# A change to a kernel

A Trainium2 kernel in raw Bass. Each change is traced through the code before it is run; then its result is given, and at the end why.

## The inputs

From the reference program:

~~~python
D_MODEL = 1024
BATCH = 1
SEQ = 256
DEPTH = 1
MIX_WIDTH = D_MODEL
PLE_DIM = 256
DA_WIDTH = MIX_WIDTH // 2
DA_HEADS = 4
DA_V_DIM = DA_WIDTH // DA_HEADS
DA_HEAD_DIM = DA_V_DIM // 2
ROT_DIM = DA_HEAD_DIM // 4
ROPE_THETA = 500000.0
Q_BLOCK = 128
HG_WIDTH = MIX_WIDTH - DA_WIDTH
HG_HEADS = 4
HG_KEY_DIM = HG_WIDTH // HG_HEADS
HG_VAL_DIM = HG_WIDTH // HG_HEADS
CHUNK = 64
D_FF = 2816
CONV_WIDTH = 3
EPS = 1e-6
IN_SPLIT_SIZES = (
    DA_HEADS * 2 * DA_HEAD_DIM,
    DA_HEADS * 2 * DA_HEAD_DIM,
    DA_HEADS * DA_V_DIM,
    HG_HEADS * HG_KEY_DIM,
    HG_HEADS * HG_KEY_DIM,
    HG_HEADS * HG_KEY_DIM,
    HG_HEADS * HG_VAL_DIM,
    HG_HEADS * HG_VAL_DIM,
)
IN_COLS = sum(IN_SPLIT_SIZES)
IN_SPLIT_POINTS = tuple(int(c) for c in np.cumsum(IN_SPLIT_SIZES)[:-1])
HEAD_DIM = 64
FOX_HEADS = 8
DSA_HEADS = 8
IDX_HEADS = 8
IDX_DIM = 32
TOPK_MAX = 256
ROPE_FRACTION = 4
N_SUBLAYERS = 3
NORM_EPS = 1e-6
FOX_WIDTH = FOX_HEADS * HEAD_DIM
def setup_inputs(seed=0):
    out = dict(first_inputs(seed))
    for name, value in second_inputs(seed + 1).items():
        if name != "x":
            out[name + "_2"] = value
    return out
def setup_inputs(seed=0):
    import zlib
    import numpy as np
    out = dict(_drawn_inputs(seed))
    spreads = {}
    factors = {'lam_q1': 8.0,
     'lam_k2': 2.871,
     'hg_lb_gamma': 3.599,
     'hg_norm_g': 2.838,
     'ffn_conv_b': 5.91,
     'norm_ple_g': 7.328,
     'ada_b_2': 3.561,
     'norm_g_2': 4.03,
     'fox_f_bias_2': 64.0,
     'fox_qk_g_2': 8.0,
     'dsa_qk_g_2': 8.0}
    for name, (base, spread) in spreads.items():
        noise = np.random.default_rng([zlib.crc32(name.encode()), seed]).standard_normal(out[name].shape)
        drawn = base * np.exp(spread * noise) if base else spread * noise
        out[name] = jnp.asarray(drawn.astype(out[name].dtype))
    for name, factor in factors.items():
        out[name] = (out[name] * factor).astype(out[name].dtype)
    return out
~~~

## The kernel

This version passes the check below. Parts that the changes do not touch are left out, as marked.

~~~python
from contextlib import ExitStack
import numpy as np
import concourse.bass as bass
from concourse import mybir
ALU = mybir.AluOpType
ACT = mybir.ActivationFunctionType
F32 = mybir.dt.float32
F32R = mybir.dt.float32r
I32 = mybir.dt.int32
AXX = mybir.AxisListType.X
P = 128
S = 256
TT = S // P
D = 1024
KT = D // P
FF = 2816
FSTEP = FF // 256
ADA_UNITS = FSTEP
ADA_TAIL = (9 * D - 256 * FSTEP - 512 * FSTEP) // 256
MOD_AT = [0, 2 * FSTEP, 6 * FSTEP, 9 * KT]
X_IN, X_OUT1, X_FFN1, X_PGATE, X_FINAL, X_FFN2, X_OUT2, X_END = 0, 2, 6, 14, 18, 26, 34, 50
# ... lines 22 to 27 left out
IN1, OUT1, FFN1, PLE, PGATE = 0, 16, 20, 53, 54
# ... lines 29 to 52 left out
LEVELS = [128, 64, 32, 16, 8, 4, 2]
CONST = [("ident", 128), ("rotA", 128), ("rotI", 128), ("mean64", 128), ("causal", 256),
         ("admit", 256), ("levels", 128 * (len(LEVELS) - 1)), ("freq", 2)]
CONST_AT, CONST_N = offsets(CONST)
def constants():
# ... lines 58 to 63 left out
    for name, period, half in (("rotA", 64, 8), ("rotI", 32, 4)):
# ... lines 65 to 84 left out
def two_blocks(nc, A, out):
    with ExitStack() as ctx:
# ... lines 87 to 91 left out
        def sem(name):
            if name not in sems:
                sems[name] = ctx.enter_context(nc.semaphore(name))
            return sems[name]
# ... lines 96 to 98 left out
        adacc = sb("adacc", [512])
# ... lines 100 to 102 left out
        oh = sb("oh", [KT, S], F32R)
        ol = sb("ol", [KT, S], F32R)
# ... lines 105 to 107 left out
        trig = sb("trig", [3, 2, S])
# ... lines 109 to 123 left out
        scr = sb("scr", [SCR])
# ... lines 125 to 140 left out
        psX = ps("psX", [4, 512])
        psW = psX[:, 0:3, :]
        psS = psX[:, 3, :]
# ... lines 144 to 148 left out
        rotA, rotI, mean64 = cst("rotA"), cst("rotI"), cst("mean64")
# ... lines 150 to 173 left out
        qT, kT = take(4, S), take(4, S)
        dvt, hvt = take(TT, 512), take(TT, 512)
        hqT, gT = take(4, S), take(4, S)
        lf = take(8, S)
        kin = nb
        E = take(8, TT, 129)
        qk = [take(2, 1024) for _ in range(2)]
        AT = lf.rearrange("p (t h) s -> p t h s", t=TT)
        at_qk = [q.rearrange("p a b -> p (a b)") for q in qk]
        da_p = [at_qk[0][:, 512 * i:512 * i + 512].rearrange("p (m k) -> p m k", m=2) for i in range(2)]
        da_w = [at_qk[0][:, 1024 + 512 * i:1536 + 512 * i].rearrange("p (k q) -> p k q", k=2)
                for i in range(2)]
        da_d = [at_qk[1][:, 256 * i:256 * i + 256].rearrange("p (m q) -> p m q", m=2) for i in range(2)]
        da_s = at_qk[1][:, 512:640]
        rot1 = at_qk[1][:, 1024:1536]
        hn_sq = at_qk[0].rearrange("p (h s) -> p h s", h=8)[:, 0:4]
        hn_rt = at_qk[0].rearrange("p (h s) -> p h s", h=8)[:, 4:8]
        hn_of = at_qk[1].rearrange("p (h s) -> p h s", h=8)[:, 0:4]
        take = region()
        f_t, f_g, f_a = take(2, S), take(2, S), take(2, S)
        f_s = take(2, 512)
        adar = [take(2048) for _ in range(2)]
        nb2 = take(KT, S)
        take = region()
        fqT, fkT, dqT = take(4, S), take(4, S), take(4, S)
        fvt = take(TT, 512)
        dkT, ikT, iqT = take(S), take(S), take(2, S)
# ... lines 201 to 220 left out
        def _(sp):
            def load(b, srcs, i=0):
                if b >= RING:
                    sp.wait_ge(sem("lo_ready"), b - 2 + 3 * i)
                for n, (dst, src) in enumerate(srcs):
                    sp.dma_start(dst, src).then_inc(sem(f"raw{b % 3}"), 16)
            def cols(b, w, c0):
                return [(kview(raw[b % 3], KT), chunk_src(w, c0))]
            def rows2(b, w, r0):
                rows = slice(r0, r0 + 256) if isinstance(r0, int) else bass.ds(r0, 256)
                return [(kview(raw[b % 3], 2), w[rows, :].rearrange("(k p) n -> p k n", p=P))]
            def coldyn(b, w, c0):
                if isinstance(c0, int):
# ... lines 234 to 252 left out
            for table, at, dst in ((ROWS_A, COL_A, rowsA), (ROWS_B, COL_B, rowsB)):
                for name, cnt in table:
                    if name in rows:
                        sp.dma_start(dst[at[name]:at[name] + cnt, :], rows[name]).then_inc(small_load, 16)
# ... lines 257 to 271 left out
            for j in range(4):
                load(OUT1 + j, cols(OUT1 + j, A["w_out"][0], 256 * j))
            adaw = A["ada_w_2"][0].rearrange("(k p) n -> p k n", p=P)
            def ada(u, tile, r=0, cols=256, k0=0, ks=KT):
                if not (isinstance(u, int) and u == 0):
                    sp.wait_ge(sem(f"ada{r}_used"), u)
                c0 = P * tile
                c = slice(c0, c0 + cols) if isinstance(c0, int) else bass.ds(c0, cols)
                sp.dma_start(kview(adar[r], ks), adaw[:, k0:k0 + ks, c]).then_inc(sem(f"ada{r}_loaded"), 16)
# ... lines 281 to 286 left out
            def ffn(b, w1, w3, w2, piece, peel):
                load(b, cols(b, w1, 0))
                load(b + 1, cols(b + 1, w3, 0))
                if peel > 1:
                    sp.wait_ge(sem("x_ready"), X_OUT2 + 1)
# ... lines 292 to 314 left out
            sp.wait_ge(sem("x_ready"), X_OUT1 + 1)
# ... lines 316 to 339 left out
            ffn(FFN3, *(A[f"ffn2_{w}_2"][0] for w in ("w1", "w3", "w2")), tail, ADA_TAIL)
# ... lines 341 to 350 left out
        def _(act):
            a_ = nc.scalar
            def hi(b, i=0):
                if isinstance(i, int) and b + 3 * i >= CHUNKS:
                    return
                act.wait_ge(sem(f"raw{b % 3}"), raw_count(b, i))
                if b >= RING:
                    act.wait_ge(sem("wt_used"), b - 2 + 3 * i)
                a_.copy(whi[b % 3][:, :], raw[b % 3][:, :]).then_inc(sem("hi_ready"), 1)
            def norm(m, need, shift, meanwhile=None):
                for k in range(KT):
                    act.wait_ge(sem("x_ready"), need(k))
# ... lines 363 to 377 left out
                act.wait_ge(sem("lev_diff"), n + 1)
                a_.activation(qk[n % 2], qk[n % 2], ACT.Exp).then_inc(sem("lev_exp"), 1)
# ... lines 380 to 385 left out
            norm(0, lambda k: 2, lambda k: zero, lambda: (hi(0), hi(1)))
            act.wait_ge(sem("p_tr"), 1)
            a_.copy(pTh[:, :, :], psW[:, 2, :].rearrange("p (k s) -> p k s", k=2)).then_inc(sem("p_hi"), 1)
            def log_f(heads):
                act.wait_ge(sem("in1_read_act"), 4)
# ... lines 391 to 395 left out
            for j, (what, c0) in enumerate(IN1_COLS):
                hi(IN1 + j + 2)
                bank = psW[:, j % 3, :]
# ... lines 399 to 402 left out
                act.wait_ge(sem("wt_used"), IN1 + j + 1)
                if what in ("zf", "zb"):
                    d = (4 if what == "zb" else 0) + half
                    a_.activation(lf[:, d:d + 2, :], two, ACT.Sigmoid).then_inc(sem("sg_ready"), 1)
                    a_.activation(kin[:, d:d + 2, :], two, ACT.Sigmoid, scale=-1.0).then_inc(sem("in1_read_act"), 1)
                elif what == "g":
                    a_.activation(gT[:, half:half + 2, :], two, ACT.Sigmoid).then_inc(sem("gsig_ready"), 1)
                elif what == "hv":
                    a_.copy(hvt[:, :, (j % 2) * 256:(j % 2) * 256 + 256], two).then_inc(sem("in1_read_act"), 1)
                elif what in ("dq", "dk"):
                    a_.copy((qT if what == "dq" else kT)[:, half:half + 2, :], two).then_inc(sem("in1_read_act"), 1)
                elif what == "dv":
                    a_.copy(dvt[:, :, (j % 2) * 256:(j % 2) * 256 + 256], two).then_inc(sem("in1_read_act"), 1)
                if j == 5:
                    act.wait_ge(sem("reduced"), 1)
                    a_.activation(trig[:, :, 1, :], red, ACT.Sin).then_inc(sem("act_set"), 1)
                    a_.activation(kr, red, ACT.Abs).then_inc(sem("act_set"), 1)
                    act.wait_ge(sem("act_set"), 2)
                    a_.activation(trig[:, :, 0, :], kr, ACT.Sin, bias=halfpi, scale=-1.0).then_inc(sem("act_set"), 1)
# ... lines 422 to 429 left out
            def head_norm(tag, src, step, o_ready, per_half):
                for half in range(2):
                    act.wait_ge(sem(o_ready), per_half * (half + 1))
                    a_.activation(hn_sq[:, 2 * half:2 * half + 2, :], src(half), ACT.Square).then_inc(sem(f"{tag}_sq"), 1)
                for half in range(2):
                    act.wait_ge(sem(f"{tag}_mean"), half + 1)
                    a_.activation(hn_rt[:, 2 * half:2 * half + 2, :], psA[:, half, :].rearrange("p (a s) -> p a s", a=2),
                                  ACT.Sqrt, bias=eps).then_inc(sem(f"{tag}_root"), 1)
                for half in range(2):
                    act.wait_ge(sem(f"{tag}_of"), half + 1)
# ... lines 440 to 445 stand in the diff
                if n >= 2:
                    act.wait_ge(sem("da_pt"), n - 1)
                for m in range(2):
                    a_.activation(da_p[n % 2][:, m, :], psX[:, 2 * (n % 2) + m, 0:256], ACT.Exp,
                                  bias=da_s[:, 16 + 2 * n + m:17 + 2 * n + m], scale=0.125,
                                  accum_out=da_s[:, 32 + 2 * n + m:33 + 2 * n + m]).then_inc(sem("da_exp"), 1)
                act.wait_ge(sem("da_pt"), n + 1)
                if h >= 2:
                    act.wait_ge(sem("da_oh"), h - 1)
# ... lines 455 to 461 stand in the diff
                    if f == 0:
                        act.wait_ge(sem("conv_ready"), i + 1)
                    else:
                        act.wait_ge(sem("wt_used"), b + 3 * i + (1 if isinstance(i, int) and i == 0 else 0))
                    a_.activation(f_g, f_t if f == 0 else psW[:, 0, :].rearrange("p (a s) -> p a s", a=2),
                                  ACT.Gelu if f == 0 else ACT.Silu).then_inc(sem("ge_ready"), 1)
                def hidden_hi(i, q=0):
                    act.wait_ge(sem("actf_ready"), FSTEP * f + i + 1)
                    a_.copy(oh[:, q:q + 2, :], f_a).then_inc(sem("fhi_ready"), 1)
                def step(i):
                    hi(b + 5, i)
                    act.wait_ge(sem("actf_ready"), FSTEP * f + i + 1)
                    gate(i + 1)
                    if isinstance(i, int):
                        hidden_hi(i + 1, 2)
                        hi(b + 6, i)
                        hi(b + 7, i)
                        return
                    hi(b + 6, i)
                    hi(b + 7, i)
                    act.wait_ge(sem("wt_used"), b + 5 + 3 * i)
                    hidden_hi(i + 1)
                hi(b + 2)
# ... lines 485 to 487 left out
                hi(b + 3)
                hi(b + 4)
# ... lines 490 to 493 left out
            norm(1, lambda k: X_OUT1 + k // 2 + 1, lambda k: zero)
# ... lines 495 to 497 left out
            hi(PLE + 2)
            for j in range(4):
                hi(PGATE + j + 2)
                act.wait_ge(sem("wt_used"), PGATE + j + 1)
                if j >= 2:
                    act.wait_ge(sem("x_ready"), X_PGATE + j - 1)
                a_.activation(f_s[:, j % 2, :], psW[:, j % 3, :], ACT.Sigmoid).then_inc(sem("pg_sig"), 1)
# ... lines 505 to 508 left out
            def head_rms(n, width, post=None):
# ... lines 510 to 512 left out
                a_.activation(m_rt[:, 0:width], psS[:, 0:width], ACT.Sqrt, bias=eps).then_inc(sem("m_root"), 1)
            for j, (what, c0) in enumerate(IN2_COLS[:GB]):
                hi(IN2 + j + 2)
                if j - 1 in NORM_AT:
                    head_rms(NORM_AT.index(j - 1), 256 if IN2_COLS[j - 1][0] == "misc" else 512)
                act.wait_ge(sem("wt_used"), IN2 + j + 1)
                bank = psW[:, j % 3, :]
# ... lines 520 to 543 left out
            def softmax_heads(tag, base):
# ... lines 545 to 557 left out
                for c in range(2):
                    act.wait_ge(sem(f"{tag}_pv"), 4 * c + 4)
                    dst = slice(4 * base + 2 * c, 4 * base + 2 * c + 2)
                    a_.copy(oh[:, dst, :], psA[:, 2 + c, :].rearrange("p (a s) -> p a s", a=2)).then_inc(sem(f"{tag}_ohi"), 1)
# ... lines 562 to 570 left out
            for c in range(4):
                hi(IN2 + GB + c + 2)
                act.wait_ge(sem("wt_used"), IN2 + GB + c + 1)
                a_.copy(gbS[:, 2 * c:2 * c + 2, :], psX[:, c, :].rearrange("p (a s) -> p a s", a=2)).then_inc(sem("gb_read"), 1)
# ... lines 575 to 578 left out
            for c in range(2):
                hi(BRANCH + 2 * c + 2)
                hi(BRANCH + 2 * c + 3)
# ... lines 582 to 585 left out
            for j in range(4):
                hi(OUT2 + j + 2)
# ... lines 588 to 595 left out
        def _(dve):
            v_ = nc.vector
            chain = [0, 0, 0]
            def link(ins):
                chain[0] += 1
                ins.then_inc(sem("dve_link"), 1)
                dve.wait_ge(sem("dve_link"), chain[0] + chain[1] * chain[2])
            def lo(b, i=0):
                if isinstance(i, int) and b + 3 * i >= CHUNKS:
                    return
                dve.wait_ge(sem("hi_ready"), b + 1 + 3 * i)
                v_.tensor_tensor(wlo[b % 3][:, :], raw[b % 3][:, :], whi[b % 3][:, :].bitcast(F32),
                                 ALU.subtract).then_inc(sem("lo_ready"), 1)
            def modulation(pieces, c0, c1):
                dve.wait_ge(sem("ada_sum"), pieces)
                link(v_.tensor_tensor(modT[:, c0:c1], psS[:, 256 + c0:256 + c1], colB("ada_b", c0, c1 - c0), ALU.add))
            def gains(s):
                link(v_.scalar_tensor_tensor(gain2[:, 8 * s:8 * s + 8], modT[:, 24 * s + 8:24 * s + 16], 1.0,
                                             colB("norm_g", 8 * s, 8), ALU.add, ALU.mult))
            def norm(m, gain, shift):
                dve.wait_ge(sem("root_ready"), m + 1)
                if m == 3:
# ... lines 618 to 620 left out
                    v_.scalar_tensor_tensor(f_t[:, 0, :], f_g[:, 0, :], eps, psW[:, 1, 0:S],
                                            ALU.mult, ALU.add).then_inc(sem("both_ready"), 1)
# ... lines 623 to 629 left out
                def low(k):
                    dve.wait_ge(sem("hhi_ready"), KT * m + k + 1)
                    v_.scalar_tensor_tensor(hl[:, k, :], nb[:, k, :], shift(k), hh[:, k, :].bitcast(F32),
                                            ALU.add, ALU.subtract).then_inc(sem("hlo_ready"), 1)
# ... lines 634 to 651 left out
            v_.tensor_copy(xT[:, 0:4, :], accv[:, 0:4, :]).then_inc(sem("x_ready"), 1)
            dve.wait_ge(sem("x_copy"), 1)
            dve.wait_ge(sem("cols_ready"), 1)
            v_.tensor_scalar(subg, colA("subln"), 1.0 - LAMBDA_INIT, None, ALU.mult).then_inc(sem("x_ready"), 1)
# ... lines 656 to 664 left out
            link(v_.tensor_tensor(mx, ge[:, :, 0, :], ge[:, :, 1, :], ALU.add))
# ... lines 666 to 668 left out
            v_.tensor_scalar(omlb, lb, -1.0, 1.0, ALU.mult, ALU.add).then_inc(sem("lb_ready"), 1)
            lo(0)
            lo(1)
            norm(0, lambda k: colA("norm_mix", k), lambda k: zero)
            dve.wait_ge(sem("p_hi"), 1)
            v_.tensor_tensor(pTl[:, :, :], psW[:, 2, :].rearrange("p (k s) -> p k s", k=2), pTh[:, :, :].bitcast(F32),
                             ALU.subtract).then_inc(sem("p_lo"), 1)
            def angles(part):
# ... lines 677 to 688 left out
                elif part == 1:
                    link(v_.tensor_scalar(kr, ang, float(1 / (2 * np.pi)), magic, ALU.mult, ALU.add))
                    link(v_.tensor_scalar(kr, kr, -magic, None, ALU.add))
                elif part == 2:
                    link(v_.scalar_tensor_tensor(red, kr, -c1, ang, ALU.mult, ALU.add))
                    link(v_.scalar_tensor_tensor(red, kr, -c2, red, ALU.mult, ALU.add))
                else:
                    link(v_.scalar_tensor_tensor(red, kr, -c3, red, ALU.mult, ALU.add))
# ... lines 697 to 704 left out
            def diffs(n):
                if n >= 2:
                    dve.wait_ge(sem("lev_mm"), n - 1)
                if n == 0:
                    Q, K = qk_of(n)
                    tot_b = Eb[:, :, 0, 128:129].broadcast_to([P, 4, P])
                    tot_f = Ef[:, :, 0, 128:129].broadcast_to([P, 4, P])
# ... lines 712 to 714 left out
                    v_.tensor_copy(K[:, :, 1, :], Eb[:, :, 1, 0:128]).then_inc(sem("lev_diff"), 1)
# ... lines 716 to 723 left out
                for r in range(1):
                    mf = f0[:, :, :, H:H + 1].broadcast_to([P, 8, nb_, H])
                    mb = b0[:, :, :, H:H + 1].broadcast_to([P, 8, nb_, H])
# ... lines 727 to 729 left out
                    v_.tensor_tensor(k[:, :, :, H:B], b0[:, :, :, H:B], mb, ALU.subtract).then_inc(sem("lev_diff"), 1)
            def scaled(n):
                dve.wait_ge(sem("lev_exp"), n + 1)
# ... lines 733 to 747 left out
            def place(n):
                dve.wait_ge(sem("lev_mm"), n + 1)
                for t in range(TT):
                    src = psA[:, 2 * (n % 2) + t, :].rearrange("p (h s) -> p h s", h=4)
                    if n == 0:
                        dst = AT[:, t, :, P * (1 - t):P * (1 - t) + P]
                    else:
                        dst = AT[:, t, :, P * t:P * t + P]
                    if n <= 1:
                        ins = v_.tensor_copy(dst, src)
                    else:
# ... lines 759 to 762 left out
                        m = m.bitcast(I32).unsqueeze(1).broadcast_to([P, 4, P])
                        ins = v_.copy_predicated(dst, m, src)
                ins.then_inc(sem("lev_placed"), 1)
                dve.wait_ge(sem("lev_placed"), n + 1)
            nlev = len(LEVELS) + 2
            def level(n):
                if n + 1 < nlev - 1:
                    diffs(n + 1)
                if n < nlev - 1:
                    scaled(n)
                else:
                    dve.wait_ge(sem("lev_mm"), n - 1)
                    v_.tensor_tensor(qk[n % 2][:, 1, :], kin[:, 0:4].rearrange("p h s -> p (h s)"),
                                     kin[:, 4:8].rearrange("p h s -> p (h s)"), ALU.add).then_inc(sem("lev_qk"), 1)
                if n >= 1:
                    place(n - 1)
            for j, (what, c0) in enumerate(IN1_COLS):
                lo(IN1 + j + 2)
                half = (j % 2) * 2
                two = psW[:, j % 3, :].rearrange("p (a s) -> p a s", a=2)
# ... lines 783 to 787 left out
                elif what == "hq":
                    dve.wait_ge(sem("wt_used"), IN1 + j + 1)
                    v_.tensor_copy(hqT[:, half:half + 2, :], two).then_inc(sem("in1_read_dve"), 1)
                if j == 4:
                    for i in range(2):
                        v_.tensor_tensor_reduce(lamp[:, i, :], lamr[:, 2 * i, :], lamr[:, 2 * i + 1, :], 1.0, 0.0,
                                                ALU.mult, ALU.add, lamt[:, i:i + 1]).then_inc(sem("lam_ready"), 1)
                if j == 5:
                    dve.wait_ge(sem("in1_read_act"), 4)
# ... lines 797 to 799 left out
                if j in (7, 8):
# ... lines 801 to 804 left out
                    for d in range(4 * (j - 7), 4 * (j - 7) + 4):
                        dve.wait_ge(sem("lf_ready"), d + 1)
                        for t in range(TT):
                            ins = v_.tensor_tensor_scan(E[:, d, t, 1:129], ones[:, :], lf[:, d, P * t:P * t + P], 0.0,
                                                        ALU.mult, ALU.add)
                if j == 8:
                    link(ins)
                    dve.wait_ge(sem("lam_exp"), 1)
                    v_.scalar_tensor_tensor(nlam, lamt[:, 3:4], -LAMBDA_INIT, lamt[:, 2:3], ALU.add,
                                            ALU.subtract).then_inc(sem("setup_done"), 1)
                if j == 9:
# ... lines 816 to 823 stand in the diff
                    hs = slice(2 * half, 2 * half + 2)
                    dve.wait_ge(sem(f"{tag}_root"), half + 1)
                    link(v_.reciprocal(hn_rt[:, hs, :], hn_rt[:, hs, :]))
                    ins = v_.scalar_tensor_tensor(hn_of[:, hs, :], src(half), gain, hn_rt[:, hs, :], ALU.mult, ALU.mult)
                    if silu:
                        link(ins)
                        ins = v_.tensor_tensor(hn_of[:, hs, :], hn_of[:, hs, :], gT[:, hs, :], ALU.mult)
                    ins.then_inc(sem(f"{tag}_of"), 1)
                for half in range(2):
                    dve.wait_ge(sem(f"{tag}_ohi"), half + 1)
# ... lines 834 to 859 stand in the diff
                link(v_.tensor_reduce(da_s[:, 2 * n:2 * n + 2], sc, AXX, ALU.max))
                v_.tensor_scalar(da_s[:, 16 + 2 * n:18 + 2 * n], da_s[:, 2 * n:2 * n + 2], -0.125, None,
                                 ALU.mult).then_inc(sem("da_max"), 1)
                dve.wait_ge(sem("da_exp"), 2 * n + 2)
                link(v_.reciprocal(da_s[:, 48 + 2 * n:50 + 2 * n], da_s[:, 32 + 2 * n:34 + 2 * n]))
                if n >= 2:
                    dve.wait_ge(sem("da_pt"), n - 1)
                v_.tensor_scalar(da_d[n % 2][:, 0, :], ident, da_s[:, 48 + 2 * n:49 + 2 * n], None, ALU.mult)
                v_.tensor_scalar(da_d[n % 2][:, 1, :], ident, da_s[:, 49 + 2 * n:50 + 2 * n], nlam, ALU.mult,
# ... lines 869 to 875 stand in the diff
            gatep = psW[:, 0, :].rearrange("p (a s) -> p a s", a=2)
            upp = psW[:, 1, :].rearrange("p (a s) -> p a s", a=2)
            def conv(f, nb_, i, first):
                dve.wait_ge(sem("wt_used"), nb_ + 1 + 3 * i)
                if first:
                    dve.wait_ge(sem("ge_ready"), FSTEP * f + i + first)
                for t in range(2):
                    def tap(j):
                        if isinstance(i, int):
# ... lines 885 to 887 left out
                    link(v_.tensor_scalar(ft, gatep[:, t, :], tap(1), tap(3), ALU.mult, ALU.add))
                    link(v_.scalar_tensor_tensor(ft[:, 1:S], gatep[:, t, 0:S - 1], tap(0), ft[:, 1:S], ALU.mult, ALU.add))
                    ins = v_.scalar_tensor_tensor(ft[:, 0:S - 1], gatep[:, t, 1:S], tap(2), ft[:, 0:S - 1], ALU.mult, ALU.add)
                ins.then_inc(sem("conv_ready"), 1)
            def ada_piece(u, r=0, ks=KT, group=None):
# ... lines 893 to 895 left out
                elif isinstance(u, int) and u == 0:
# ... lines 897 to 899 left out
                w, acc = kview(adar[r], ks), adacc[:, 0:2048 // ks]
                for k in range(ks):
# ... lines 902 to 904 left out
                    else:
                        ins = v_.scalar_tensor_tensor(acc, w[:, k, :], c, acc, ALU.mult, ALU.add)
                    if k < ks - 1:
                        link(ins)
                ins.then_inc(sem(f"ada{r}_used"), 1)
            def hidden(f, nb_, i, first):
                dve.wait_ge(sem("wt_used"), nb_ + 1 + 3 * i)
# ... lines 912 to 915 left out
            def hidden_lo(f, i, first, q=0):
                dve.wait_ge(sem("fhi_ready"), FSTEP * f + 1 + i + first)
                dve.wait_ge(sem("actf_ready"), FSTEP * f + 1 + i + first)
                v_.tensor_tensor(ol[:, q:q + 2, :], f_a, oh[:, q:q + 2, :].bitcast(F32), ALU.subtract).then_inc(sem("flo_ready"), 1)
            def piece(f, i, part):
# ... lines 921 to 924 left out
                if f == 2 and part and isinstance(i, int) and i + 1 < ADA_TAIL:
                    ada_piece(i + 1 + 2 * FSTEP)
            def step(f, b, i):
                last = isinstance(i, int) and i == FSTEP - 2
                if f == 0:
                    conv(f, b + 2, i, 1)
                lo(b + 5, i)
# ... lines 932 to 936 left out
                lo(b + 6, i)
                if not last:
                    piece(f, i, 1)
                lo(b + 7, i)
                if not last:
                    hidden_lo(f, i, 1)
            def ffn(b, f, gate):
                lo(b + 2)
# ... lines 945 to 947 left out
                lo(b + 3)
                hidden(f, b + 1, 0, 0)
                piece(f, -1, 1)
                lo(b + 4)
                hidden_lo(f, 0, 0)
                peel = ADA_TAIL - 1 if f == 2 else 0
# ... lines 954 to 963 left out
                if f:
                    modulation((f + 1) * FSTEP if f == 1 else 2 * FSTEP + ADA_TAIL, MOD_AT[f], MOD_AT[f + 1])
                    g = modT[:, 48 * f - 32:48 * f - 24]
                    link(v_.tensor_scalar(g, g, 0.5, None, ALU.mult))
                for k in range(KT):
                    if k % 2 == 0:
                        dve.wait_ge(sem("acc_done"), 3 * f + k // 2 + 1) if k < 6 else dve.wait_ge(sem("wt_used"), b + 33)
                    if gate is None:
                        ins = v_.tensor_tensor(xT[:, k, :], xT[:, k, :], accv[:, k, :], ALU.add)
                    else:
                        ins = v_.scalar_tensor_tensor(xT[:, k, :], accv[:, k, :], gate(k), xT[:, k, :], ALU.mult, ALU.add)
                    ins.then_inc(sem("x_ready"), 1)
# ... lines 976 to 978 left out
            lo(PLE + 2)
            for j in range(4):
                lo(PGATE + j + 2)
                dve.wait_ge(sem("pg_sig"), j + 1)
                dve.wait_ge(sem("wt_used"), PLE + 1)
# ... lines 984 to 986 left out
                v_.tensor_tensor(xT[:, v, :], xT[:, v, :], sg, ALU.add).then_inc(sem("x_ready"), 1)
            norm(3, lambda k: f_s[:, 0, k:k + 1], lambda k: modT[:, k:k + 1])
            link(v_.reciprocal(rstd[:, :], rootv[:, :]))
            for k in range(KT):
                v_.scalar_tensor_tensor(xT[:, k, :], xT[:, k, :], colA("final", k), rstd[:, :],
                                        ALU.mult, ALU.mult).then_inc(sem("x_ready"), 1)
# ... lines 993 to 996 left out
            def normed(n):
# ... lines 998 to 1002 left out
                dst = {"fq": fqT, "fk": fkT, "dq": dqT}.get(what)
                dst = dkT if dst is None else dst[:, 2 * (n % 2):2 * (n % 2) + 2, :].rearrange("p a s -> p (a s)")
                v_.scalar_tensor_tensor(dst, psW[:, NORM_AT[n] % 3, 0:w], gain, m_rt[:, 0:w], ALU.mult, ALU.mult).then_inc(sem("in2_read_dve"), 1)
            for j, (what, c0) in enumerate(IN2_COLS[:GB]):
                lo(IN2 + j + 2)
                if j - 1 in NORM_AT:
                    normed(NORM_AT.index(j - 1))
                if (what, c0) == ("misc", 1):
                    dve.wait_ge(sem("wt_used"), IN2 + j + 1)
                    v_.tensor_scalar(lgs[0][0:8, :], psA[0:8, 0, 0:S], ffb, None, ALU.add).then_inc(sem("ff_x"), 1)
# ... lines 1013 to 1017 left out
            link(v_.tensor_tensor_scan(Fc[0:8, :], one[0:8, :].broadcast_to([8, S]), lgs[2][0:8, :], 0.0, ALU.mult, ALU.add))
            v_.tensor_copy(Fc[64:72, :], Fc[0:8, :]).then_inc(sem("F_ready"), 1)
            def rotate_pairs(n):
                if n >= 5:
                    return
                x, table = ((dqT[:, 0:2, :], 1), (dqT[:, 2:4, :], 1), (iqT, 2), (dkT, 1), (ikT, 2))[n]
# ... lines 1024 to 1028 left out
                rotary(x, x, r, table, 2 if two else 1,
                       m_xn.rearrange("p (a s) -> p a s", a=2) if two else m_xn[:, 0:S]).then_inc(sem("rot2_done"), 1)
            def softmax_heads(tag, bias0, bias1, between=None):
                for h in range(8):
# ... lines 1033 to 1035 left out
                    bank = psW[:, h % 3, :]
                    for qt in range(2):
# ... lines 1038 to 1040 left out
                        link(v_.tensor_tensor_reduce(v, s, b, 1.0, -3e38, ALU.add, ALU.max, m_s[:, c:c + 1]))
# ... lines 1042 to 1049 left out
            def out_lo(tag, base):
                for c in range(2):
                    dve.wait_ge(sem(f"{tag}_ohi"), c + 1)
                    dst = slice(4 * base + 2 * c, 4 * base + 2 * c + 2)
                    v_.tensor_tensor(ol[:, dst, :], psA[:, 2 + c, :].rearrange("p (a s) -> p a s", a=2),
                                     oh[:, dst, :].bitcast(F32), ALU.subtract).then_inc(sem(f"{tag}_olo"), 1)
# ... lines 1056 to 1060 left out
            for qt in range(2):
# ... lines 1062 to 1064 left out
                for h in range(8):
# ... lines 1066 to 1068 left out
                    else:
                        ins = v_.scalar_tensor_tensor(sc, r, iwt[:, qt, h:h + 1], sc, ALU.mult, ALU.add)
# ... lines 1071 to 1075 left out
                link(v_.tensor_tensor(d, d, cst("admit")[:, P:2 * P], ALU.add))
# ... lines 1077 to 1081 left out
                lo(IN2 + GB + 2 + qt)
            lo(BRANCH)
            lo(BRANCH + 1)
            softmax_heads("dsa", sc0, sc1)
            out_lo("dsa", 1)
            for c in range(2):
                lo(BRANCH + 2 * c + 2)
                lo(BRANCH + 2 * c + 3)
                dve.wait_ge(sem("wt_used"), BRANCH + 2 * c + 2)
                for t in range(2):
# ... lines 1092 to 1094 left out
                    ya, yb = ((psX if c else psA)[:, i + t, :].rearrange("p (a s) -> p a s", a=2) for i in (0, 2))
# ... lines 1096 to 1101 left out
                    v_.tensor_tensor(mg, ga, gb, ALU.add).then_inc(sem("mg_ready"), 1)
# ... lines 1103 to 1106 left out
            for j in range(4):
                lo(OUT2 + j + 2)
                dve.wait_ge(sem("wt_used"), OUT2 + j + 1)
                for t in range(2):
                    k = 2 * j + t
                    v_.scalar_tensor_tensor(xT[:, k, :], psA[:, j, 256 * t:256 * t + 256], modT[:, 40 + k:41 + k],
                                            xT[:, k, :], ALU.mult, ALU.add).then_inc(sem("x_ready"), 1)
# ... lines 1114 to 1116 left out
        def _(pe):
            def have(b, i=0):
                pe.wait_ge(sem("lo_ready"), b + 1 + 3 * i)
            def mm3(dst, ws, w, xh, xl, start, stop):
                wh, wl = (w(kview(b, ws[1])) for b in (whi[ws[0] % 3], wlo[ws[0] % 3]))
                pe.matmul(dst, wh, xh, start=start, stop=False, skip_group_check=True)
                pe.matmul(dst, wh, xl, start=False, stop=False, skip_group_check=True)
                return pe.matmul(dst, wl, xh, start=False, stop=stop, skip_group_check=True)
            def mm3t(dst, ws, w, xh, xl, start, stop):
                wh, wl = (w(kview(b, ws[1])) for b in (whi[ws[0] % 3], wlo[ws[0] % 3]))
                pe.matmul(dst, xh, wh, start=start, stop=False, skip_group_check=True)
                pe.matmul(dst, xh, wl, start=False, stop=False, skip_group_check=True)
                return pe.matmul(dst, xl, wh, start=False, stop=stop, skip_group_check=True)
            def gemm(b, bank, xh, xl, i=0, first=None, merged=False):
                have(b, i)
                order = [(t, k) for t in range(2) for k in range(KT)]
                if first is not None or merged:
                    order = [(t, k) for k in range(KT) for t in range(2)]
                for t, k in order:
                    if first is not None and t == 0:
                        pe.wait_ge(sem("hlo_ready"), KT * first + k + 1)
                    if merged and t == 0 and k % 2 == 0:
                        pe.wait_ge(sem("mg_lo"), k // 2 + 1)
                    start = k == 0 and (t == 0 or not (merged or first is not None))
                    ins = mm3(bank[:, 256 * t:256 * t + 256], (b, KT), lambda w: w[:, k, P * t:P * t + P],
                              xh[:, k, :], xl[:, k, :], start, k == KT - 1)
                ins.then_inc(sem("wt_used"), 1)
            def gemm_tok(b, bank):
                have(b)
# ... lines 1146 to 1149 left out
                ins.then_inc(sem("wt_used"), 1)
# ... lines 1151 to 1173 left out
            for k in range(2):
                for t in range(TT):
                    ins = pe.transpose(psW[:, 2, 256 * k + P * t:256 * k + P * t + P], ptok[:, t, P * k:P * k + P], ident)
            ins.then_inc(sem("p_tr"), 1)
            nlev = len(LEVELS) + 2
            def level(n):
# ... lines 1180 to 1182 left out
                for t in range(TT):
                    for h in range(4):
                        k = qk[n % 2][:, 1, :].rearrange("p (h s) -> p h s", h=4)[:, h, P * t:P * t + P]
                        tq = 1 - t if n == 0 else t
                        q = (hqT if n == nlev - 1 else qk[n % 2][:, 0, :].rearrange("p (h s) -> p h s", h=4))[:, h, P * tq:P * tq + P]
# ... lines 1188 to 1190 left out
            for j, (what, c0) in enumerate(IN1_COLS):
                if j == 2:
                    pe.wait_ge(sem("p_lo"), 1)
                if j >= 3:
                    r = j - 3
                    if r < 4:
                        pe.wait_ge(sem("in1_read_act"), r + 1)
                    elif r < 8:
                        pe.wait_ge(sem("in1_read_dve"), r - 3)
                    else:
                        pe.wait_ge(sem("in1_read_act"), r - 3)
                if what in ("hv", "dv"):
                    gemm_tok(IN1 + j, psW[:, j % 3, :])
                else:
                    gemm(IN1 + j, psW[:, j % 3, :], hh, hl, first=0 if j == 0 else None)
                if j - 1 in LEVEL_AT:
# ... lines 1207 to 1212 stand in the diff
                for t in range(TT):
                    ins = pe.matmul(psA[:, 2 + h // 2, 256 * (h % 2):256 * (h % 2) + 256], hvt[:, t, P * h:P * h + P],
# ... lines 1215 to 1223 stand in the diff
                    pe.matmul(psA[:, half, :], ones128[:, :], hn_sq[:, 2 * half:2 * half + 2, :].rearrange("p a s -> p (a s)"),
                              start=True, stop=True).then_inc(sem(f"{tag}_mean"), 1)
            head_means("hg")
            pe.wait_ge(sem("rot1_done"), 4)
            pe.wait_ge(sem("hg_of"), 2)
            def scores(n):
                h, qt = n // 2, n % 2
                if n >= 2:
                    pe.wait_ge(sem("da_exp"), 2 * (n - 2) + 2)
                for m in range(2):
                    r = slice(64 * m, 64 * m + 64)
                    ins = pe.matmul(psX[:, 2 * (n % 2) + m, 0:256], qT[r, h, P * qt:P * qt + P], kT[r, h, :],
# ... lines 1236 to 1249 left out
                    ins = pe.matmul(psA[:, 2 + h // 2, 256 * (h % 2):256 * (h % 2) + 256], dvt[:, kt, P * h:P * h + P],
                                    da_w[h % 2][:, kt, :], start=(kt == 0 and h % 2 == 0), stop=(kt == 1), skip_group_check=True)
                ins.then_inc(sem("da_oh"), 1)
            scores(0)
            for n in range(8):
                if n < 7:
                    scores(n + 1)
                da_pt(n)
                if n >= 2 and n % 2 == 0:
# ... lines 1259 to 1270 stand in the diff
                for o in range(KT):
                    for k in range(2):
                        ins = mm3(accv[:, o, :], (b, 2), lambda w: w[:, k, P * o:P * o + P], oh[:, k, :], ol[:, k, :], False, False)
                ins.then_inc(sem("wt_used"), 1)
            def ada_sums(f, i):
                if f == 1:
                    pe.wait_ge(sem("ada1_used"), i + 1)
                else:
                    pe.wait_ge(sem("ada0_used"), f * FSTEP + i + 1)
                n = 4 if f == 1 else 2
                c0 = 256 + n * i + MOD_AT[f]
                for k in range(n):
                    dst = psS[:, c0 + k:c0 + k + 1] if isinstance(i, int) else psS[:, bass.ds(c0 + k, 1)]
                    ins = pe.matmul(dst, adacc[:, P * k:P * k + P], ones[:, 0:1], start=True, stop=True,
                                    skip_group_check=True)
                ins.then_inc(sem("ada_sum"), 1)
            def ffn(b, f, m, acc_free):
                pe.wait_ge(sem(acc_free[0]), acc_free[1])
                for a in range(4):
                    pe.matmul(psA[:, a, :], zeros[:, :], zeros[:, 0:1].broadcast_to([P, 512]), start=True, stop=False, skip_group_check=True)
                gemm(b, psW[:, 0, :], hh, hl, first=m)
                gemm(b + 1, psW[:, 1, :], hh, hl)
# ... lines 1293 to 1302 stand in the diff
                    step(i)
                with pe.Fori(peel, FSTEP - 2) as i:
                    step(i)
                step(FSTEP - 2)
                have(b + 32)
                pe.wait_ge(sem("flo_ready"), FSTEP * (f + 1))
                for o in range(KT):
                    for k in range(2):
                        ins = mm3(accv[:, o, :], (b + 32, 2), lambda w: w[:, k, P * o:P * o + P], oh[:, 2 + k, :], ol[:, 2 + k, :],
                                  False, k == 1)
                    if o % 2:
                        ins.then_inc(sem("acc_done" if o < KT - 1 else "wt_used"), 1)
                    if o == 1 and f < 2:
                        ada_sums(f, FSTEP - 1)
# ... lines 1317 to 1324 left out
            pe.wait_ge(sem("x_ready"), X_FFN1 + KT)
            have(PLE)
            for o in range(KT):
                for k in range(2):
                    ins = mm3(accv[:, o, :], (PLE, 2), lambda w: w[:, k, P * o:P * o + P], pTh[:, k, :], pTl[:, k, :],
                              o % 2 == 0 and k == 0, k == 1)
            ins.then_inc(sem("wt_used"), 1)
            for j in range(4):
                if j == 3:
                    pe.wait_ge(sem("pg_sig"), 1)
                gemm(PGATE + j, psW[:, j % 3, :], hh, hl, first=2 if j == 0 else None)
# ... lines 1336 to 1338 left out
            for k in range(KT):
                pe.wait_ge(sem("sq2_ready"), k + 1)
                ins = pe.matmul(psW[:, 1, 0:S], ones1k[:, :], nb2[:, k, :], start=(k == 0), stop=(k == KT - 1))
            ins.then_inc(sem("mean2_ready"), 1)
            ffn(FFN2, 1, 3, ("x_ready", X_PGATE + 4))
# ... lines 1344 to 1350 left out
            for j, (what, c0) in enumerate(IN2_COLS[:GB]):
                b = IN2 + j
                bank = psW[:, j % 3, :]
# ... lines 1354 to 1359 left out
                elif (what, c0) == ("misc", 1):
                    have(b)
                    for k in range(KT):
                        mm3(psA[:, 0, 0:S], (b, KT), lambda w: w[:, k, 8:136], hh[:, k, :], hl[:, k, :], k == 0, k == KT - 1)
# ... lines 1364 to 1370 left out
                    ins.then_inc(sem("wt_used"), 1)
                else:
                    gemm(b, bank, hh, hl, first=4 if j == 0 else None)
# ... lines 1374 to 1379 left out
            def rotate_pairs(n):
# ... lines 1381 to 1384 left out
                rot, x = ((rotA, dqT[:, 0:2, :]), (rotA, dqT[:, 2:4, :]), (rotI, iqT), (rotA, dkT), (rotI, ikT))[n]
                if n < 3:
                    x = x.rearrange("p a s -> p (a s)")
                pe.matmul(psS[:, 0:512 if n < 3 else S], rot, x, start=True, stop=True).then_inc(sem("rot2"), 1)
            pe.wait_ge(sem("F_ready"), 1)
            def softmax_heads(tag, score, v_of, prev, between=None):
                def sc(h):
                    if h >= 3:
                        pe.wait_ge(sem(f"{tag}_max"), 2 * (h - 3) + 2)
                    score(h, psW[:, h % 3, :]).then_inc(sem(f"{tag}_sc"), 1)
# ... lines 1395 to 1403 left out
                def pv(h):
# ... lines 1405 to 1408 left out
                    dst = psA[rows, 2 + t // 2, 256 * (t % 2):256 * (t % 2) + 256]
                    pe.matmul(dst, v_of(h, 0), w[:, 0:256], start=(t % 2 == 0), stop=False, skip_group_check=True)
                    pe.matmul(dst[:, P:2 * P], v_of(h, 1), w[:, 256:384], start=False, stop=True,
# ... lines 1412 to 1425 left out
            def fox_score(h, bank):
                r = slice(64 * (h % 2), 64 * (h % 2) + 64)
                for qt in range(2):
                    w = P * (qt + 1)
                    dst = bank[:, P * qt:P * qt + w]
                    q = slice(P * qt, P * qt + P)
                    pe.matmul(dst, fqT[r, h // 2, q], fkT[r, h // 2, 0:w], start=(qt == 0), stop=False, skip_group_check=True)
                    c = 64 * (h % 2) + h
                    pe.matmul(dst, Fc[r, q], ident[r, c:c + 1].broadcast_to([64, w]), start=False, stop=False, skip_group_check=True)
                    ins = pe.matmul(dst, negid[r, c:c + 1].broadcast_to([64, P]), Fc[r, 0:w], start=False, stop=True, skip_group_check=True)
# ... lines 1436 to 1459 left out
            for c in range(4):
                gemm(IN2 + GB + c, psX[:, c, :], hh, hl)
# ... lines 1462 to 1465 left out
            for j in range(4):
                b, c, br = BRANCH + j, j // 2, j % 2
                have(b)
                for o in range(4):
                    for k in range(4):
                        ins = mm3((psX if c else psA)[:, 2 * br + o // 2, 256 * (o % 2):256 * (o % 2) + 256], (b, 4),
                                  lambda w: w[:, k, P * o:P * o + P], oh[:, 4 * br + k, :], ol[:, 4 * br + k, :],
                                  k == 0 and o % 2 == 0, k == 3)
                ins.then_inc(sem("wt_used"), 1)
            for j in range(4):
                gemm(OUT2 + j, psA[:, j, :], hh, hl, merged=j == 0)
            means(5)
            ffn(FFN3, 2, 5, ("x_ready", X_OUT2 + KT))
            pe.wait_ge(sem("x_ready"), X_END)
# ... lines 1480 to 1504 left out
~~~

## The check

Each version is built for the chip and then run in the instruction-level simulator with its race detector on. The run must end, and the outputs must be finite and agree with the reference within bounds. A version can fail by a data race, a semaphore race, a deadlock, NaN or inf, wrong values, a read of memory that it has not written, or a refusal by the build. The simulator fills memory that was never written with NaN and refuses most reads of bytes that still belong to an earlier tile.

## Change 1, to the kernel above

~~~diff
--- before.py
+++ after.py
@@ -440,6 +440,7 @@
                     at = step + 2 * half
                     a_.copy(oh[:, at:at + 2, :], hn_of[:, 2 * half:2 * half + 2, :]).then_inc(sem(f"{tag}_ohi"), 1)
             head_norm("hg", lambda h: psA[:, 2 + h, :].rearrange("p (a s) -> p a s", a=2), 4, "hg_o", 1)
+            hi(OUT1 + 2)
             for n in range(8):
                 h, qt = n // 2, n % 2
                 act.wait_ge(sem("da_max"), n + 1)
@@ -455,7 +456,7 @@
                 a_.copy(da_w[h % 2][:, :, P * qt:P * qt + P],
                         psA[:, n % 2, 0:256].rearrange("p (k q) -> p k q", k=2)).then_inc(sem("da_wt"), 1)
             head_norm("da", lambda h: psA[:, 2 + h, :].rearrange("p (a s) -> p a s", a=2), 0, "da_oh", 2)
-            for j in range(4):
+            for j in range(1, 4):
                 hi(OUT1 + j + 2)
             def ffn(b, f):
                 def gate(i):
@@ -816,8 +817,26 @@
                     diffs(0)
                 if j in LEVEL_AT:
                     level(LEVEL_AT.index(j))
+            def rotary(dst, src, rot, table, width, tmp):
+                c = trig[:, table, 0, :]
+                s = trig[:, table, 1, :]
+                if width == 2:
+                    c, s = (x.unsqueeze(1).broadcast_to([P, 2, S]) for x in (c, s))
+                link(v_.tensor_tensor(tmp, rot, s, ALU.mult))
+                link(v_.tensor_tensor(dst, src, c, ALU.mult))
+                return v_.tensor_tensor(dst, dst, tmp, ALU.add)
+            def rotate(n):
+                x = (qT, kT)[n % 2][:, 2 * (n // 2):2 * (n // 2) + 2, :]
+                dve.wait_ge(sem("rot1"), n + 1)
+                if n:
+                    dve.wait_ge(sem("rot1_done"), n)
+                rotary(x, x, psX[:, n, :].rearrange("p (a s) -> p a s", a=2), 0, 2,
+                       rot1.rearrange("p (a s) -> p a s", a=2)).then_inc(sem("rot1_done"), 1)
             for n in range(len(LEVEL_AT), nlev):
                 level(n)
+                if n >= nlev - 3:
+                    rotate(n - nlev + 3)
+            rotate(3)
             place(nlev - 1)
             def head_norm(tag, src, gain, step, silu):
                 for half in range(2):
@@ -834,26 +853,8 @@
                     at = step + 2 * half
                     v_.tensor_tensor(ol[:, at:at + 2, :], hn_of[:, 2 * half:2 * half + 2, :], oh[:, at:at + 2, :].bitcast(F32),
                                      ALU.subtract).then_inc(sem(f"{tag}_olo"), 1)
-            def rotary(dst, src, rot, table, width, tmp):
-                c = trig[:, table, 0, :]
-                s = trig[:, table, 1, :]
-                if width == 2:
-                    c, s = (x.unsqueeze(1).broadcast_to([P, 2, S]) for x in (c, s))
-                link(v_.tensor_tensor(tmp, rot, s, ALU.mult))
-                link(v_.tensor_tensor(dst, src, c, ALU.mult))
-                return v_.tensor_tensor(dst, dst, tmp, ALU.add)
-            def rotate(n):
-                x = (qT, kT)[n % 2][:, 2 * (n // 2):2 * (n // 2) + 2, :]
-                dve.wait_ge(sem("rot1"), n + 1)
-                if n:
-                    dve.wait_ge(sem("rot1_done"), n)
-                rotary(x, x, psX[:, n, :].rearrange("p (a s) -> p a s", a=2), 0, 2,
-                       rot1.rearrange("p (a s) -> p a s", a=2)).then_inc(sem("rot1_done"), 1)
-            rotate(0)
-            rotate(1)
             head_norm("hg", lambda h: psA[:, 2 + h, :].rearrange("p (a s) -> p a s", a=2), colA("hgnorm"), 4, True)
-            rotate(2)
-            rotate(3)
+            lo(OUT1 + 2)
             for n in range(8):
                 dve.wait_ge(sem("da_sc"), n + 1)
                 sc = psX[:, 2 * (n % 2):2 * (n % 2) + 2, 0:256]
@@ -869,7 +870,8 @@
                                  ALU.mult).then_inc(sem("da_diag"), 1)
             head_norm("da", lambda h: psA[:, 2 + h, :].rearrange("p (a s) -> p a s", a=2), subg, 0, False)
             for j in range(4):
-                lo(OUT1 + j + 2)
+                if j:
+                    lo(OUT1 + j + 2)
                 dve.wait_ge(sem("wt_used"), OUT1 + j + 1)
                 x = xT[:, 2 * j:2 * j + 2, :]
                 v_.tensor_tensor(x, x, psW[:, j % 3, :].rearrange("p (a s) -> p a s", a=2), ALU.add).then_inc(sem("x_ready"), 1)
@@ -1207,6 +1209,11 @@
                     level(LEVEL_AT.index(j - 1))
             for n in range(len([j for j in LEVEL_AT if j < 15]), nlev):
                 level(n)
+                if n >= nlev - 4:
+                    m = n - nlev + 4
+                    pe.wait_ge(sem("in1_read_act"), 12)
+                    x = (qT, kT)[m % 2][:, 2 * (m // 2):2 * (m // 2) + 2, :].rearrange("p a s -> p (a s)")
+                    pe.matmul(psX[:, m, :], rotA, x, start=True, stop=True).then_inc(sem("rot1"), 1)
             pe.wait_ge(sem("lev_placed"), nlev)
             pe.wait_ge(sem("in1_read_act"), 12)
             for h in range(4):
@@ -1215,9 +1222,6 @@
                                     AT[:, t, h, :], start=(t == 0 and h % 2 == 0), stop=(t == 1), skip_group_check=True)
                 if h % 2:
                     ins.then_inc(sem("hg_o"), 1)
-            for n in range(4):
-                x = (qT, kT)[n % 2][:, 2 * (n // 2):2 * (n // 2) + 2, :].rearrange("p a s -> p (a s)")
-                pe.matmul(psX[:, n, :], rotA, x, start=True, stop=True).then_inc(sem("rot1"), 1)
             def head_means(tag):
                 for half in range(2):
                     pe.wait_ge(sem(f"{tag}_sq"), half + 1)
@@ -1259,12 +1263,22 @@
                     da_pv(n // 2 - 1)
             da_pv(3)
             head_means("da")
+            def out_half(j, ks, t0_start, stop):
+                have(OUT1 + j)
+                for t in range(2):
+                    for k in ks:
+                        ins = mm3(psW[:, j % 3, 256 * t:256 * t + 256], (OUT1 + j, KT), lambda w: w[:, k, P * t:P * t + P],
+                                  oh[:, k, :], ol[:, k, :], t0_start and t == 0 and k == ks[0], stop and k == ks[-1])
+                return ins
             pe.wait_ge(sem("hg_olo"), 2)
+            pe.wait_ge(sem("da_exp"), 16)
+            for j in range(3):
+                out_half(j, range(4, KT), True, False)
             pe.wait_ge(sem("da_olo"), 2)
-            for j in range(4):
-                if j == 3:
-                    pe.wait_ge(sem("x_ready"), 3)
-                gemm(OUT1 + j, psW[:, j % 3, :], oh, ol)
+            for j in range(3):
+                out_half(j, range(4), False, True).then_inc(sem("wt_used"), 1)
+            pe.wait_ge(sem("x_ready"), X_OUT1 + 1)
+            gemm(OUT1 + 3, psW[:, 0, :], oh, ol)
             def down(b, i, f, first):
                 have(b, i)
                 pe.wait_ge(sem("flo_ready"), FSTEP * f + i + first)
@@ -1293,10 +1307,12 @@
                 def step(i):
                     pe.wait_ge(sem("ge_ready" if f else "conv_ready"), FSTEP * f + i + 1)
                     gemm(b + 2, psW[:, 0, :], hh, hl, i)
-                    if f < 2 or (isinstance(i, int) and i < ADA_TAIL):
+                    if f == 1:
                         ada_sums(f, i)
                     pe.wait_ge(sem("actf_ready"), FSTEP * f + i + 1)
                     gemm(b + 3, psW[:, 1, :], hh, hl, i)
+                    if f == 0 or (f == 2 and isinstance(i, int) and i < ADA_TAIL):
+                        ada_sums(f, i)
                     down(b + 4, i, f, 1)
                 peel = ADA_TAIL if f == 2 else 0
                 for i in range(peel):
~~~

### Trace

1. Hunks in order.
 - ACT: `hi(OUT1 + 2)` moves ahead of the attention loop, and the later loop becomes `range(1, 4)`. Buffer whi[0] (b=18); semaphores hi_ready, wt_used.
 - DVE: `rotary` and `rotate` move up. rotate(0), (1), (2) follow level(6), (7), (8), and rotate(3) precedes `place(nlev - 1)`. Touches rot1, qT, kT, trig, psX banks 0..3; semaphores rot1, rot1_done.
 - DVE: the old rotate calls around the "hg" head norm go, and `lo(OUT1 + 2)` is added after it.
 - DVE: the output loop skips `lo` at j = 0.
 - PE: the rotA matmuls move into the level loop, m = 0..3 after level(5)..level(8).
 - PE: the old rotA loop is deleted.
 - PE: the output projection is split by k halves over psW banks 0..2, with waits on da_exp 16 and x_ready.
 - PE: in ffn, `ada_sums` moves after `gemm(b + 3)` for f = 0 and f = 2.

2. hi/lo of chunk 18. `hi` waits `wt_used` >= 16, which the sixteen IN1 gemms give. `lo` waits hi_ready 19, and ACT issues that hi after its "hg" copies. DVE reaches lo after its own "hg" work, which needs only those earlier ACT copies. The DVE order lo(18), then lo(19) at j = 1 keeps lo_ready in sequence. It closes.

3. Rotation matmuls against the projection readers of psX. Banks 0..2 are psW, last used by IN1 j = 15, 13, 14. Does m = 0 overwrite an unread bank? `pe.wait_ge(sem("in1_read_act"), 12)` stands before it. Twelve of the sixteen projections increment in1_read_act and the four others are on in1_read_dve, whose counts were awaited at r = 4..7. All readers are done, and the same wait covers the ACT writes of qT and kT. Level matmuls go to psA, so the banks do not meet.

4. Trip numbers of the levels. LEVELS has 7 entries, so nlev = 9 and n runs 0..8. DVE rotates when n >= 6. PE multiplies when n >= 5: m=0 after level 5, m=1 after 6, m=2 after 7, m=3 after 8. rotate(r) waits rot1 >= r + 1, so rotate(0) needs PE level(5), rotate(1) level(6), rotate(2) level(7) and rotate(3) level(8). PE level(8) needs the lev_qk of DVE level(8), issued before rotate(2). No cycle shows. The values of LEVEL_AT are left out. The count assumes that its levels end before 6 on DVE and before 5 on PE.

5. The temporary. `rot1 = at_qk[1][:, 1024:1536]`, and at_qk[1] is qk[1] of shape (2, 1024) flattened. Element 1024 is therefore qk[1][:, 1, 0]. rot1 is qk[1][:, 1, 0:512], the K half of odd levels for h = 0..3, t = 0,1 in part: with "p (h s)" and s = 256, it holds heads 0 and 1. The line is not in the diff. Are odd levels finished when rotate(0) runs?

6. DVE level(6) runs `diffs(7)` because 7 < 8. It waits lev_mm >= 6, then writes qk[7 % 2] = qk[1], ending with the K half and `.then_inc(sem("lev_diff"), 1)`. Next `scaled(6)` waits lev_exp 7, and `place(5)` waits lev_mm 6. Then rotate(0) waits rot1 >= 1 and issues `v_.tensor_tensor(tmp, rot, s, ALU.mult)` with tmp = rot1.

7. Meanwhile ACT, for n = 7, does `act.wait_ge(sem("lev_diff"), n + 1)` and `a_.activation(qk[n % 2], qk[n % 2], ACT.Exp)`, reading and writing all of qk[1]. DVE must wait lev_exp >= 8 to follow it. That wait is in `scaled(7)`, inside level(7), after rotate(0).

8. Could another wait give that order indirectly? lev_exp 7 covers exponent 6, which ACT issues before exponent 7. lev_mm 6 covers PE level(5). rot1 1 covers the first rotation matmul, after PE level(5). in1_read_act 12 concerns projection copies. None depends on exponent 7. The engines are independent and order themselves only by semaphores, as the Trainium skill's architecture page says. The DVE write to qk[1][:, 1, 0:512] and the ACT read and write of those bytes are unordered on every schedule.

9. The second trip. Level(7) has no diffs. scaled(7) waits lev_exp 8, prepares qk[1] for PE, and place(6) waits lev_mm 7. rotate(1) waits rot1 >= 2, given after PE level(6), and rot1_done 1, then writes rot1. PE level(7) reads `qk[n % 2][:, 1, :]` = qk[1][:, 1, :] and finishes only at lev_mm 8, which DVE awaits in place(7), in level(8). This is also unordered.

10. The last trips. level(8) waits lev_mm 7, writes qk[0], and place(7) waits lev_mm 8. rotate(2) and rotate(3) write rot1 after PE has left qk[1]. PE level(8) reads qk[0] and hqT. Both close. In the old code all rotations came after place(8), whose lev_mm 9 wait protected qk[1].

11. If the clobber were serialised, level 7 keys for heads 0 and 1 would hold rotation products instead of differences. Values would go wrong too, but that is a consequence of the same overlap.

12. Output projection. Banks 0..2 were score banks. The last exponents are covered by da_exp 16, and the DVE maxima precede them through da_max. The upper halves start each bank once at t = 0, k = 4. The t = 1 region then finds cleared bits and overwrites, by the PSUM page of the Trainium skill. The lower halves add without a start. Three chunks occupy all three weight slots; chunk 18 is present through the moved hi and lo. Chunk 19 needs wt_used 17, given by the lower half of j = 0. PE waits x_ready 3, given by DVE after j = 0, before bank 0 is reused. It closes.

13. ada_sums. For f = 0 it still waits ada0_used and writes bank 3 columns with its own start per column. It moves behind one more gemm, with DVE's ada piece needing nothing from it in the printed lines. Lines 893 to 904 are partly left out. No fault shows there.

14. Weighing: the overlap in steps 6 to 8 comes first, followed by the one in step 9. Both are missing orderings that hold on every schedule, so the forecast is that the race detector reports rot1 against qk[1] before the output comparison matters.

Verdict before the run: it fails with a data race (chance of passing: 4 in 100).

### Result

The version failed with a data race.

~~~text
RaceCondition: Single-core race (core 0)
WRITE(scr) without proper synchronization with prior op WRITE(scr) which is Activation instruction #77, but this WRITE is only synchronized with Activation instructions through #76.
Prior Instruction I-566 : ACT Activation wait:S[lev_diff]>=8 out=[dt.float32@scr_set+12304:[[14400, 128], [1, 2048]]] in=[dt.float32@scr_set+12304:[[14400, 128], [1, 2048]], 0, 1, 0] func=ActivationFunctionType.Exp  update:S[lev_exp]++1
Current Instruction I-1640 : DVE TensorTensor wait:S[rot1]>=1 out=[dt.float32@scr_set+13328:[[14400, 128], [1, 512]]] in=[dt.float32@psX_set:[[2048, 128], [1, 512]], dt.float32@trig_set+256:[[1536, 128], [0, 2], [1, 256]]] op=AluOpType.mult  update:S[dve_link]++1
~~~

## Trying a fix

Steps 5 to 9 found this: ACT #77 (I-566, `lev_diff` 8) exponentiates `qk[1]` at scr+12304, while I-1640 writes `rot1` at +13328 knowing ACT only through #76. `rot1` needs storage outside both `qk` buffers; `adacc` has 512 floats and serves later.

~~~diff
--- before.py
+++ after.py
@@ -186,5 +186,5 @@
         da_d = [at_qk[1][:, 256 * i:256 * i + 256].rearrange("p (m q) -> p m q", m=2) for i in range(2)]
         da_s = at_qk[1][:, 512:640]
-        rot1 = at_qk[1][:, 1024:1536]
+        rot1 = adacc[:, 0:512]
         hn_sq = at_qk[0].rearrange("p (h s) -> p h s", h=8)[:, 0:4]
         hn_rt = at_qk[0].rearrange("p (h s) -> p h s", h=8)[:, 4:8]
~~~

The early rotations then share no temporary bytes with ACT's exponent for level 7 or PE's read of `qk[1]`, so both overlaps close without moving a wait. `adacc` is fp32 and exactly 512 wide; its printed uses are the ada pieces and sums in ffn, after the rotations. The risk is a left-out use or alias of `adacc` during the levels, or a later fault in the split output projection or moved `ada_sums`; both look sound in printed lines. Chance of passing: 87 in 100.

The patched version failed with a data race.

~~~text
RaceCondition: Single-core race (core 0)
WRITE(scr) without proper synchronization with prior op READ(scr) which is DVE instruction #197, but this WRITE is only synchronized with DVE instructions through #195.
Prior Instruction I-1699 : DVE TensorTensor wait:S[hg_ohi]>=2 out=[dt.float32r@ol_set+1536:[[2048, 128], [1, 512]]] in=[dt.float32@scr_set+12816:[[14400, 128], [1, 512]], dt.float32@oh_set+1536:[[2048, 128], [1, 512]]] op=AluOpType.subtract  update:S[hg_olo]++1
Current Instruction I-1703 : DVE TensorReduce wait:S[da_sc]>=1 out=[dt.float32@scr_set+12816:[[14400, 128], [1, 2]]] in=[dt.float32@psX_set:[[2048, 128], [512, 2], [1, 256]]] op=AluOpType.max axis=AxisListType.X  update:S[dve_link]++1
~~~

### A second try, on top of the first

The first try's fault is gone: I-1640 is no longer reported, and another race shows that it hid. DVE #197, I-1699, is the second "hg" residual; it reads `hn_of` heads 2 and 3, scr+12816 for 512, and raises `hg_olo`. I-1703 writes `da_s[:, 0:2]`, the start of `at_qk[1][:, 512:640]`, the same address. Its wait `da_sc` 1 comes through `scores(0)` behind `hg_of` 2, which covers DVE only through #195. Formerly `rotate(2)` and `rotate(3)` stood after the head norm, and their `link` waits covered #197; change 1 moved them and left only `lo(OUT1 + 2)`, whose wait on ACT's `hi_ready` covers neither residual. DVE must wait for `hg_olo` 2 before the attention loop, which covers both halves and the later `da_d` writes.

~~~diff
--- before.py
+++ after.py
@@ -855,4 +855,5 @@
                                      ALU.subtract).then_inc(sem(f"{tag}_olo"), 1)
             head_norm("hg", lambda h: psA[:, 2 + h, :].rearrange("p (a s) -> p a s", a=2), colA("hgnorm"), 4, True)
+            dve.wait_ge(sem("hg_olo"), 2)
             lo(OUT1 + 2)
             for n in range(8):
~~~

`hg_olo` is raised once per half by DVE itself, both before this wait, so it ends at 2 and cannot deadlock; it orders the reductions behind both reads of `hn_of`. ACT's later writes follow through `da_max`. After the "da" norm, the wait on `wt_used` 17 stands behind `da_olo` 2. What remains unproved by a run is the split projection and the moved `ada_sums`, whose partner waits are partly left out. Chance of passing: 86 in 100.

The patched version passed the check.

The passing run confirms both repairs together, in the simulator only; the patched version was not run on a chip. `rot1` in `adacc` and the wait on `hg_olo` cure both faults. The wait stands before `lo(OUT1 + 2)`, which does not touch `hn_of`, so that subtraction also waits for the residuals. The early rotations and the split projection stay. No run tested the projection or `ada_sums` hunk alone.

## Why change 1 failed

The deciding rule comes from the code and the messages: a DVE write needs a wait or an explicit drain that covers the last access of its bytes, and in the check this holds also for an earlier read on the same engine. In the first kernel every rotate followed `place(nlev - 1)`, which waits lev_mm 9.

The second fault falls under the same rule: `da_s` lies inside `hn_of`, and the waits of `rotate(2)` and `rotate(3)` had protected it. It is an earlier read and a later write on one engine, with `lo(OUT1 + 2)` issued between them. No run shows that a chip would meet it, so the wait on `hg_olo` is shown only to satisfy the check.

A chip could be harmed by the first overlap too: the Trainium skill's architecture page says engines run in parallel, ordered only by semaphores, and calls unsynced access to the same memory a real hazard.

The trace in hindsight. The forecast was right, and by the reported cause. Steps 5 to 8 decided it. One phrase in step 5 is false: "for h = 0..3, t = 0,1 in part". The 512 elements are heads 0 and 1 whole, as the step's end says. Step 2 is wrong that DVE's "hg" work needs only ACT's copies: it also waits for ACT's `hg_root`, which stands behind PE's `hg_mean`. ACT issues those roots before `hi(OUT1 + 2)` too, so the step's conclusion stands.

Step 9 named a second overlap, PE `level(7)` reading the K half while `rotate(1)` writes. The patched version lacks it, since `rot1` is in `adacc`.

The trace missed the waits lost between the "hg" norm and `da_s`, which the run of the first try reported. Step 4 rested on the left-out LEVEL_AT and step 13 on left-out lines. The pass bears out in the simulator the conclusions of steps 12 and 13, about the split projection and the moved `ada_sums`.

To carry over. When work is moved earlier into a double-buffered loop, check whether its temporary aliases one of the loop's buffers, and which wait covers the last access of each other engine at the new place. Check too which later reuse relied on the waits that moved away, on the same engine as well.
